# A change to a kernel

A Trainium2 kernel in raw Bass for eight cores. Each change is traced through the code before it is run; then its result is given, and at the end why.

## The inputs

From the reference program:

~~~python
D_MODEL = 1024
BATCH = 1
SEQ = 512
DEPTH = 1
CHUNK = 64
EPS = 1e-6
NEG_INF = -1e30
SSD_EXPAND = 2
D_SSD = SSD_EXPAND * D_MODEL
SSD_HEAD_DIM = 64
SSD_HEADS = D_SSD // SSD_HEAD_DIM
SSD_GROUPS = 4
SSD_STATE = 128
CONV_K = 4
CONV_DIM = D_SSD + 2 * SSD_GROUPS * SSD_STATE
ATTN_HEAD_DIM = 64
ATTN_HEADS = D_MODEL // ATTN_HEAD_DIM
ATTN_KV_HEADS = 4
ROPE_DIM = ATTN_HEAD_DIM // 4
ROPE_THETA = 500000.0
IDX_HEADS = 8
IDX_DIM = 64
DSA_MAX_TOPK = 256
QBLOCK = 128
IN_SIZES = (D_SSD, CONV_DIM, SSD_HEADS,
            ATTN_HEADS * ATTN_HEAD_DIM, ATTN_KV_HEADS * ATTN_HEAD_DIM, ATTN_KV_HEADS * ATTN_HEAD_DIM,
            IDX_HEADS * IDX_DIM, IDX_DIM, IDX_HEADS,
            D_MODEL, D_MODEL)
IN_DIM = sum(IN_SIZES)
PEER_HEADS = 8
PEER_TOPK = 16
N_KEYS = 128
N_EXPERTS = N_KEYS * N_KEYS
PEER_DKEY = 128
PEER_BLOCK = 128
kernel_name = "hybrid_ssd_dsa_peer_adaln_block"
~~~

The reference program's inputs, by name, type and shape, before any split over the cores:

~~~text
x: float32 [1, 512, 1024]
c: float32 [1, 1024]
positions: int32 [1, 512]
w_ada: float32 [1, 1024, 6144]
b_ada: float32 [1, 6144]
g_norm1: float32 [1, 1024]
g_norm2: float32 [1, 1024]
w_in: float32 [1, 1024, 9320]
conv_w: float32 [1, 4, 3072]
conv_b: float32 [1, 3072]
dt_bias: float32 [1, 32]
a_log: float32 [1, 32]
d_skip: float32 [1, 32]
g_ssd: float32 [1, 2048]
q_norm_g: float32 [1, 64]
k_norm_g: float32 [1, 64]
w_ssd_br: float32 [1, 2048, 1024]
w_attn_br: float32 [1, 1024, 1024]
w_out: float32 [1, 1024, 1024]
w_peer_q: float32 [1, 1024, 1024]
peer_subkeys: float32 [1, 8, 2, 128, 64]
peer_u: float32 [1, 16384, 1024]
peer_v: float32 [1, 16384, 1024]
~~~

## The kernel

This version passes the check below. Parts that the changes do not touch are left out, as marked.

~~~python
from contextlib import ExitStack
from itertools import islice
import numpy as np
import concourse.bass as bass
from concourse import mybir
P = 128
CORES = 8
T, D = 512, 1024
OWN = T // CORES
OWN0 = T - OWN
NT, NK = T // P, D // P
EPS = 1e-6
BIG = 1e30
SSD_H, SSD_P, SSD_G, SSD_N = 32, 64, 4, 128
D_SSD = SSD_H * SSD_P
NY = D_SSD // P
GH = SSD_H // SSD_G
NX = (D_SSD + 2 * SSD_G * SSD_N) // P
CONV_K = 4
AH, KVH, DH = 16, 4, 64
HH = AH // 2
IH = 8
# ... lines 23 to 30 left out
CW = 512
# ... lines 32 to 34 left out
THIRD = 2 * D
# ... lines 36 to 42 left out
OWN_PRODUCTS = ("z0", "z1", "gs", "ga")
# ... lines 44 to 48 left out
def unit_names():
    u = []
# ... lines 51 to 61 stand in the diff
    u += [("br_a", j) for j in range(8)] + [("br_s", j) for j in range(16)]
    u += [("out", 4 * n + j) for n, j in OUT_UNITS] + [("pq", j) for j in range(8)]
    return u
SIDE = [("br_a", 7), ("out", OUT_UNITS[0][1]), ("out", OUT_UNITS[1][1])]
ALL_UNITS = unit_names()
UNITS = [u for u in ALL_UNITS if u not in SIDE]
UNIT_AT = {n: i for i, n in enumerate(UNITS)}
VEC_ORDER = {u: i for i, u in enumerate(u for u in UNITS if u[0] == "ada0")}
ROW_ORDER = {u: i for i, u in enumerate(u for u in UNITS if u[0] == "row")}
SPLIT = {u: i for i, u in enumerate(u for u in UNITS if u[0] == "b" or u[0].startswith("xs"))}
KV_ORDER = {u: i for i, u in enumerate(u for u in UNITS if u[0] == "kv")}
PE_UNITS = [u for u in ALL_UNITS if u not in SPLIT and u not in VEC_ORDER and u not in ROW_ORDER and u not in KV_ORDER]
# ... lines 74 to 80 stand in the diff
    def __init__(self, eng, sem):
        self.eng, self.sem, self.n = eng, sem, 0
# ... lines 83 to 86 left out
    def wait(self, behind=0):
        if self.n > behind:
            self.eng.wait_ge(self.sem, self.n - behind)
def build(nc, A):
    F, R, U32, I32 = mybir.dt.float32, mybir.dt.float32r, mybir.dt.uint32, mybir.dt.int32
# ... lines 92 to 94 left out
    def at(name, shape, kb, dt=F):
        return nc.alloc_sbuf_tensor_at(name, shape, dt, offset=BASE + int(kb * KB))
    cpos = [64 * KB]
    def const(name, shape, dt=F):
        n = 4 * int(np.prod(shape[1:]))
        t = nc.alloc_sbuf_tensor_at(name, shape, dt, offset=BASE + cpos[0])
        cpos[0] += (n + 31) // 32 * 32
        assert cpos[0] <= 85 * KB, name
        return t
    hTh, hTl = at("hTh", [P, NK, T], 0, R), at("hTl", [P, NK, T], 16, R)
    ring = at("ring", [P, RING, UW], 32)
    ident, ones, tri, after = const("ident", [P, P]), const("ones", [P, P]), const("tri", [P, P]), const("after", [P, P])
    fold = const("fold", [P, P])
    eps = const("eps", [P, 1])
    iota16 = const("iota16", [P, PK])
    mod, cT = const("mod", [P, NK, 2]), const("cT", [P, NK])
    part, a1 = const("part", [P, 2, 2]), const("a1", [P, NK])
    pack = const("pack", [P, PACK_W])
    field = {n: pack[:, o:o + w] for n, o, w in PACK_AT}
# ... lines 114 to 123 stand in the diff
    side0 = nc.alloc_sbuf_tensor_at("side0", [P, UW], F, offset=BASE + cpos[0])
    dt, ad, w_small = const("dt", [P, NT, SSD_H]), const("ad", [P, NT, SSD_H]), const("w_small", [P, NK, NSMALL])
    sm = const("sm", [P, 96])
    xT = at("xT", [P, NK, T], 85)
    acc = at("acc", [P, 2, AC // 2], 133)
    cTz = at("cTz", [P, NK, 32], 143)
    xsq = at("xsq", [P, NK, T], 101)
    rms = at("rms", [P, 2, T], 149)
    xdec = at("xdec", [P, NT, CW], 85)
    btok = at("btok", [P, NT, SSD_G, SSD_N], 101)
# ... lines 134 to 140 stand in the diff
    st, xsk = at("st", [P, CW], 141), at("xsk", [P, CW], 143)
    mT = at("mT", [P, SSD_H, OWN], 149)
    kk = at("kk", [P, NT, KVH + 1, DH], 157)
    qq = at("qq", [P, HH + IH // 2, DH], 162)
    vt = at("vt", [P, NT, KVH * DH], 165)
# ... lines 146 to 155 left out
    ctok = at("ctok", [P, CW], 192)
    cacC = at("cacC", [P, SSD_G, OWN], 190)
# ... lines 158 to 160 left out
    hsq = at("hsq", [P, NT * KVH + HH, DH], 196)
    rot = at("rot", [P, 4, 32, ROT], 202)
    spl = at("spl", [P, 4, P], 141)
    rl = at("rl", [P, 4, T], 149)
    sco, work = at("sco", [P, T], 196), at("work", [P, T], 198)
# ... lines 166 to 172 stand in the diff
    x1, h2h, h2T = at("x1", [P, CW], 165), at("h2h", [P, CW], 167), at("h2T", [P, 4, P], 169)
    x1sq = at("x1sq", [P, CW], 171)
    subk = at("subk", [P, PH, NKEYS], 149)
    pq, pqT = at("pq", [P, CW], 171), at("pqT", [P, QH, P], 173)
# ... lines 177 to 190 left out
    rows = [at(f"row{i}", [P, D], kb) for i, kb in enumerate(row_kb)]
    NB, OVER_RING = len(row_kb), len(row_kb) - RING
    ctx = ExitStack()
    with ctx:
        bank = [ctx.enter_context(nc.psum_tensor(f"bank{i}", [P, 512], F)) for i in range(8)]
# ... lines 196 to 200 left out
        first_in, small_in = sem("first_in"), sem("small_in")
# ... lines 202 to 205 left out
        kv_hi, kv_lo = sem("kv_hi"), sem("kv_lo")
        late_in, row_mm, row_out, row_added = sem("late_in"), sem("row_mm"), sem("row_out"), sem("row_added")
        row_scaled, h_hi = sem("row_scaled"), sem("h_hi")
        h_lo, w_hi, w_lo = sem("h_lo"), sem("w_hi"), sem("w_lo")
        sq_done, sq_pair, ssq_done, mean_done = sem("sq_done"), sem("sq_pair"), sem("ssq_done"), sem("mean_done")
        root_done, h_ready = sem("root_done"), sem("h_ready")
        kv_done, kv_out, small_done, small_out = sem("kv_done"), sem("kv_out"), sem("small_done"), sem("small_out")
        qi_done, qi_out, q_done, q_out = sem("qi_done"), sem("qi_out"), sem("q_done"), sem("q_out")
        rope_arg, rope_done, k_ready, q_ready = sem("rope_arg"), sem("rope_done"), sem("k_ready"), sem("q_ready")
        sp_dve, sp_act, ad_done = sem("sp_dve"), sem("sp_act"), sem("ad_done")
        c_done, c_first, c_conv, c_ready = sem("c_done"), sem("c_first"), sem("c_conv"), sem("c_ready")
# ... lines 217 to 219 left out
        tp_done, tp_out = sem("tp_done"), sem("tp_out")
# ... lines 221 to 232 left out
        sc_done, sc_out = sem("sc_done"), sem("sc_out")
        idx_ready, side_in, gexp_done, dot_done = sem("idx_ready"), sem("side_in"), sem("gexp_done"), sem("dot_done")
# ... lines 235 to 241 stand in the diff
            product_done[name] = (own_done, b + 1)
        def unit(u):
            return side[SIDE.index(u)][:] if u in SIDE else ring[:, UNIT_AT[u] % RING]
        def wait_unit(eng, u):
            if u in SIDE:
                eng.wait_ge(side_in, 16 * len(SIDE))
                return
            i = UNIT_AT[u]
            eng.wait_ge(unit_in[i % RING], 16 * (i // RING + 1))
        def lo_hi(t, h):
            return t[64 * h:64 * h + 64]
        @block.sync
        def _(sp):
            sp.dma_start(cT[:], A["cT"]).then_inc(c_in, 16)
            def load(i):
                if i >= RING:
                    old = UNITS[i - RING]
                    if old in VEC_ORDER:
                        sp.wait_ge(ada_used, VEC_ORDER[old] + 1)
                    elif old in ROW_ORDER:
                        sp.wait_ge(row_added, ROW_ORDER[old] + 1)
                    elif old in KV_ORDER:
                        sp.wait_ge(kv_lo, KV_ORDER[old] + 1)
                    elif old in SPLIT:
                        sp.wait_ge(w_lo, SPLIT[old] + 1)
                    elif old in PE_ORDER:
                        sp.wait_ge(unit_used, PE_ORDER[old] + 1)
                    else:
                        sp.wait_ge(*product_done[old[0]])
                sp.dma_start(ring[:, i % RING], A["units"][i]).then_inc(unit_in[i % RING], 16)
            x3 = A["xT"].rearrange("p (k t) -> p k t", k=NK)
            for k in range(0, NK, 2):
                sp.dma_start(xT[:, k:k + 2], x3[:, k:k + 2]).then_inc(x_in[k // 2], 16)
# ... lines 275 to 299 stand in the diff
                    sp.wait_ge(cb_done, 1)
                    sp.wait_ge(w_done, 1)
                    for n, u in enumerate(SIDE):
                        sp.dma_start(side[n][:], A["side"][n]).then_inc(side_in, 16)
                if UNITS[i] == ("pq", 0):
                    sp.wait_ge(y_out, SSD_G)
                    sp.dma_start(subk[:], A["subkeys"].rearrange("p (h n) -> p h n", n=NKEYS)).then_inc(subk_in, 16)
                load(i)
            sp.wait_ge(out_made, 1)
            sp.dma_start(A["out"], outh[:]).then_inc(out_done, 16)
            sp.wait_ge(out_done, 16)
        @block.gpsimd
        def _(pool):
# ... lines 313 to 328 left out
            pool.sem_inc(consts_made, 1)
            def low_part(u):
                m = SPLIT[u]
                pool.wait_ge(w_hi, m + 1)
                pool.tensor_tensor(wlo[m % 2][:], unit(u), whi[:, m % 2].bitcast(F), ALU.subtract).then_inc(w_lo, 1)
            for u in UNITS:
                if u in SPLIT:
                    low_part(u)
                elif u in ROW_ORDER:
                    row, k = u[1] // NK, u[1] % NK
                    if k == 0:
# ... lines 340 to 344 left out
                        pool.tensor_scalar(ada[:], unit(u), cT[:, 0:1], 0.0, ALU.mult, ALU.add).then_inc(row_added, 1)
                    else:
                        pool.wait_ge(row_scaled, ROW_ORDER[u] - row)
                        pool.wait_ge(row_added, ROW_ORDER[u])
                        pool.tensor_tensor(ada[:], ada[:], unit(u), ALU.add).then_inc(row_added, 1)
# ... lines 350 to 365 left out
        def _(act):
            step = Steps(act, act_step)
            act.wait_ge(c_in, 16)
            act.activation(cT[:], cT[:], ACT.Silu).then_inc(cond_done, 1)
            for k in range(NK):
                if k % 2 == 0:
                    act.wait_ge(x_in[k // 2], 16)
                act.activation(xsq[:, k], xT[:, k], ACT.Square).then_inc(sq_done, 1)
# ... lines 374 to 376 left out
            act.activation(rms[:, 0], bank[7][:], ACT.Sqrt, scale=1.0 / D, bias=eps[:]).then_inc(root_done, 1)
            def high_part(u):
                m = SPLIT[u]
                wait_unit(act, u)
                if m >= 2:
                    act.wait_ge(tile_done, m - 1)
                elif m:
                    act.wait_ge(kv_done, NK // 2 - 1 + NT)
                else:
                    act.wait_ge(kv_done, NK // 2 - 1)
                act.activation(whi[:, m % 2], unit(u), ACT.Copy).then_inc(w_hi, 1)
            tile_unit = list(SPLIT)
            def kv_high(j):
                wait_unit(act, ("kv", j))
                if j >= 2:
                    act.wait_ge(kv_done, j - 1)
                act.activation(whi[:, j % 2], unit(("kv", j)), ACT.Copy).then_inc(kv_hi, 1)
            for n in range(NK // 2):
                act.wait_ge(ada_used, 4 * n + 4)
                act.activation(acc[:, n % 2], bank[5 + n % 2][:, 0:AC // 2], ACT.Copy).then_inc(ada_out, 1)
                act.wait_ge(mod_out, n + 1)
                for k in (2 * n, 2 * n + 1):
                    act.activation(xT[:, k], xT[:, k], ACT.Copy, scale=a1[:, k:k + 1]).then_inc(x_scaled, 1)
                if n == 0:
                    kv_high(0)
                for k in (2 * n, 2 * n + 1):
                    act.wait_ge(h_ready, k + 1)
# ... lines 404 to 423 stand in the diff
            act.wait_ge(sp_dve, 1)
            act.activation(spl[:, 0], spl[:, 1], ACT.Exp, scale=-1.0).then_inc(sp_act, 1)
# ... lines 426 to 444 stand in the diff
                if n >= 2:
                    act.wait_ge(silu_done, n - 1)
                act.activation(cacc[:, n % 2], bank[n % 2][:], ACT.Identity, scale=convw[:, m, 3:4],
                               bias=convb[:, m:m + 1]).then_inc(tile_first, 1)
                if 0 < n < len(tile_unit) - 2:
                    high_part(tile_unit[n + 2])
            def silu(n):
                act.wait_ge(conv_done, n + 1)
                if n >= 6:
                    act.wait_ge(xt_done, n - 5)
                act.activation(bT[:, n] if n < 4 else xsl[:, n % 2], cacc[:, n % 2], ACT.Silu).then_inc(silu_done, 1)
            tp_dst = [kT[:, 0], kT[:, 1], kiT[:], qT[:].rearrange("p j c -> p (j c)"), qiT[:].rearrange("p j c -> p (j c)")]
            tp_dst += [btok[:, k].rearrange("p g n -> p (g n)") for k in range(NT)]
            def tp_evac(n):
# ... lines 459 to 477 stand in the diff
                if j % NK:
                    wait_unit(act, ("row", j))
                    act.activation(unit(("row", j)), unit(("row", j)), ACT.Copy, scale=cT[:, j % NK:j % NK + 1]).then_inc(row_scaled, 1)
# ... lines 481 to 484 left out
            for h in range(2):
                act.activation(lo_hi(eacs, h), lo_hi(bank[3], h)[:, 96 + 16 * h:112 + 16 * h], ACT.Exp).then_inc(suf_exp, 1)
# ... lines 487 to 491 left out
            def state_copy(g):
# ... lines 493 to 495 left out
                act.activation(st[:], bank[5][:], ACT.Copy).then_inc(st_out, 1)
            def y_square(g):
# ... lines 498 to 501 left out
                act.activation(ysq[p0], y[p0, CW * (g % 2):CW * (g % 2) + CW], ACT.Square,
                               accum_out=sm[p0, 64 + g:65 + g]).then_inc(ysq_done, 1)
            def y_sqrt(g):
                p0 = slice(64 * (g // 2), 64 * (g // 2) + 64)
                act.wait_ge(ysq_done, g + 1)
                act.activation(sm[p0, 72 + g:73 + g], sm[p0, 64 + g:65 + g], ACT.Sqrt, scale=1.0 / CW, bias=eps[p0]).then_inc(root_done, 1)
            def y_transposed(g):
                act.wait_ge(yt_done, g + 1)
                act.activation(yT[:, 4 * g:4 * g + 4].rearrange("p j t -> p (j t)"), bank[6][:, 0:256], ACT.Copy).then_inc(yt_out, 1)
# ... lines 511 to 514 left out
            for t in range(NY):
                a = t - ATTN0
                if 0 <= a < HH:
# ... lines 518 to 520 left out
                    act.activation(pexp[:, a % 2], pm[:, a % 2], ACT.Exp, bias=sm[:, 16 + a:17 + a],
                                   accum_out=sm[:, 24 + a:25 + a]).then_inc(exp_done, 1)
                if a == HH + 1:
                    act.wait_ge(quarters_done, 1)
                    act.activation(attnT[:].rearrange("p j c -> p (j c)"), bank[4][:], ACT.Copy).then_inc(quarters_out, 1)
# ... lines 526 to 589 left out
            for s in range(SLOTS):
# ... lines 591 to 594 left out
                act.activation(place[:, s % 8], fold[:, 0:OWN], ACT.Copy, scale=coef[:, s:s + 1]).then_inc(placed, 1)
        @block.vector
        def _(dve):
            step = Steps(dve, dve_step)
            def do(ins):
                step(ins)
                step.wait()
            def normalise(k):
                step(dve.tensor_tensor(xT[:, k], xT[:, k], rms[:, 1], ALU.mult))
            def kv_low(j):
                dve.wait_ge(kv_hi, j + 1)
                dve.tensor_tensor(wlo[j % 2][:], unit(("kv", j)), whi[:, j % 2].bitcast(F), ALU.subtract).then_inc(kv_lo, 1)
            def h_tiles(n):
# ... lines 608 to 613 left out
                dve.sem_inc(mod_out, 1)
                for k in (2 * n, 2 * n + 1):
                    dve.wait_ge(x_scaled, k + 1)
                    dve.scalar_tensor_tensor(xT[:, k], mask[:], mod[:, k, 0:1], xT[:, k], ALU.mult, ALU.add).then_inc(h_ready, 1)
                if n == 0:
                    kv_low(0)
                for k in (2 * n, 2 * n + 1):
                    dve.wait_ge(h_hi, k + 1)
                    dve.tensor_tensor(hTl[:, k], xT[:, k], hTh[:, k].bitcast(F), ALU.subtract).then_inc(h_lo, 1)
            do(dve.memset(cTz[:], 0.0))
            dve.wait_ge(cond_done, 1)
            dve.tensor_copy(cTz[:, :, 0:1], cT[:].unsqueeze(2)).then_inc(cond_done, 1)
            for k in range(0, NK, 2):
                dve.wait_ge(sq_done, k + 2)
                dve.tensor_tensor(xsq[:, k], xsq[:, k], xsq[:, k + 1], ALU.add).then_inc(sq_pair, 1)
            dve.wait_ge(root_done, 1)
# ... lines 630 to 636 stand in the diff
                    normalise(2 * n + 2)
                    normalise(2 * n + 3)
                    kv_low(n + 1)
            do(dve.tensor_copy(posf[:], posi[:]))
# ... lines 641 to 655 left out
            dve.sem_inc(rope_arg, 2)
            NKH = NT * KVH
            def head_norm(blocks, c0, n, gain):
                for x3, c in blocks:
                    m = x3.shape[1]
                    step(dve.tensor_tensor(hsq[:, c:c + m], x3, x3, ALU.mult))
                step.wait()
                do(dve.tensor_reduce(sm[:, c0:c0 + n], hsq[:, c0:c0 + n], AX.X, ALU.add))
                do(dve.tensor_scalar(sm[:, c0:c0 + n], sm[:, c0:c0 + n], 1.0 / DH, EPS, ALU.mult, ALU.add))
                dve.sem_inc(mean_done, 1)
                dve.wait_ge(root_done, 2 if c0 == 0 else 3)
                do(dve.reciprocal(sm[:, c0:c0 + n], sm[:, 32 + c0:32 + c0 + n]))
                for x3, c in blocks:
                    m = x3.shape[1]
                    step(dve.tensor_tensor(x3, x3, sm[:, c:c + m].unsqueeze(2).to_broadcast([P, m, DH]), ALU.mult))
                step.wait()
                for x3, c in blocks:
                    step(dve.tensor_tensor(x3, x3, gain[:].unsqueeze(1).to_broadcast([P, x3.shape[1], DH]), ALU.mult))
                step.wait()
            def rope(blocks):
                for x3, t, r0 in blocks:
                    n = x3.shape[1]
                    cs, sn = (tab[:, t].unsqueeze(1).to_broadcast([P, n, ROT]) for tab in (cosT, sinT))
                    t1, t2 = x3[:, :, 0:ROT], x3[:, :, ROT:2 * ROT]
                    for k, (x, tab) in enumerate(((t1, cs), (t2, sn), (t2, cs), (t1, sn))):
                        step(dve.tensor_tensor(rot[:, k, r0:r0 + n], x, tab, ALU.mult))
                step.wait()
                for x3, t, r0 in blocks:
                    n = x3.shape[1]
                    step(dve.tensor_tensor(x3[:, :, 0:ROT], rot[:, 0, r0:r0 + n], rot[:, 1, r0:r0 + n], ALU.subtract))
                    step(dve.tensor_tensor(x3[:, :, ROT:2 * ROT], rot[:, 2, r0:r0 + n], rot[:, 3, r0:r0 + n], ALU.add))
                step.wait()
            dve.wait_ge(kv_out, 2 * NT)
            head_norm([(kk[:, t, 0:KVH], KVH * t) for t in range(NT)], 0, NKH, kg)
            dve.wait_ge(rope_done, 2)
            dve.wait_ge(small_out, 2)
            rope([(kk[:, t], t, (KVH + 1) * t) for t in range(NT)])
            dve.sem_inc(k_ready, 1)
# ... lines 694 to 701 left out
            dve.sem_inc(sp_dve, 1)
# ... lines 703 to 710 left out
            do(dve.scalar_tensor_tensor(ad[:], dt[:], -1.0, alog[:].unsqueeze(1).to_broadcast([P, NT, SSD_H]), ALU.mult, ALU.mult))
            step(dve.tensor_copy(adz[:, 0:NT - 1], ad[:, 0:NT - 1]))
            do(dve.tensor_copy(adz[0:64, NT - 1], ad[0:64, NT - 1]))
# ... lines 714 to 734 stand in the diff
                for k in range(1, CONV_K):
                    ins = dve.scalar_tensor_tensor(cacc[:, n % 2, k:], bank[n % 2][:, 0:T - k], convw[:, m, 3 - k:4 - k],
                                                   cacc[:, n % 2, k:], ALU.mult, ALU.add)
                    if k < CONV_K - 1:
                        do(ins)
                    else:
                        ins.then_inc(conv_done, 1)
            def index_scores():
# ... lines 743 to 749 left out
                dve.sem_inc(ixs_done, 1)
            def index_mask():
                dve.wait_ge(fold_done, 1)
                do(dve.tensor_tensor(sco[:], bank[6][:], mask[:], ALU.mult))
                dve.sem_inc(ixm_done, 1)
# ... lines 755 to 762 left out
            def select():
# ... lines 764 to 770 left out
                do(dve.tensor_scalar(eqm[:], mask[:], -1.0, BIG, ALU.add, ALU.mult))
                do(dve.tensor_tensor(mb[:], mb[:], eqm[:], ALU.min))
            def mod_row(row, b, n):
# ... lines 774 to 781 stand in the diff
            conv(3)
# ... lines 783 to 788 left out
            dve.sem_inc(w_done, 1)
            def own_pairs():
# ... lines 791 to 793 left out
                for g in range(SSD_G):
                    dve.wait_ge(seg_exp, g + 1)
                    m8 = mT[64:128, GH * g:GH * g + GH]
                    dve.tensor_tensor(m8, m8, cbm[64:128, g].unsqueeze(1).to_broadcast([64, GH, OWN]), ALU.mult).then_inc(m_done, 1)
            def state_in(n):
# ... lines 799 to 812 left out
                dve.sem_inc(xt_out, 1)
# ... lines 814 to 816 left out
            def y_in(g):
                p0, c, _ = group(g)
# ... lines 819 to 823 left out
                dve.sem_inc(y_out, 1)
                dve.wait_ge(own_out, q + 1)
                dve.tensor_tensor(y[p0, c], y[p0, c], z[p0, c], ALU.mult).then_inc(yz_done, 1)
            def y_norm(g):
                p0, c, (ss, ms, rt, rs) = group(g)
                dve.wait_ge(root_done, g + 4)
# ... lines 830 to 959 left out
        def _(pe):
# ... lines 961 to 970 left out
            def free(name, j, ins):
                ins.then_inc(product_done[name][0] if LAST[name] == (name, j) else unit_used, 1)
            def pair(name, j, units, lhs, b, width=CW):
                wait_unit(pe, (name, j))
                n = UW // (2 * width)
                w = unit((name, j)).rearrange("p (k h c) -> p k h c", k=n, h=2)
                for a in range(n):
                    k = n * (j % units) + a
# ... lines 979 to 985 stand in the diff
                for f in range(2):
# ... lines 987 to 990 left out
            def ada_group(n):
                if n >= 2:
                    pe.wait_ge(mod_out, n - 1)
                for i in range(4):
                    ada_unit(n, i)
            def mod_cols(n):
                pe.wait_ge(ada_out, n + 1)
# ... lines 998 to 1029 stand in the diff
            for t in range(NT):
                for k in range(NK):
                    ins = pe.matmul(bank[4][:, 96 * t:96 * t + 96], xT[:, k, t * P:(t + 1) * P], w_small[:, k, 0:96],
                                    start=(k == 0), stop=(k == NK - 1))
            for h in range(2):
                for k in range(NK):
# ... lines 1036 to 1052 stand in the diff
                if n == 0:
                    pe.wait_ge(h_lo, NK)
                pe.wait_ge(w_lo, n + 1)
                hi, lo = (w.rearrange("p (k c) -> p k c", k=NK) for w in (whi[:, n % 2], wlo[n % 2][:]))
                for k in range(NK):
                    for i, (w, a) in enumerate(((hi, hTh), (hi, hTl), (lo, hTh))):
                        ins = pe.matmul(bank[n % 2][:], w[:, k], a[:, k], start=(k == 0 and i == 0), stop=(k == NK - 1 and i == 2))
                ins.then_inc(tile_done, 1)
            def prep_t(n):
                o = bank[TP_BANK[n]]
                if n == 2:
                    for t in range(NT):
                        for e in range(2):
                            ins = pe.matmul(lo_hi(o, e)[:, t * P:(t + 1) * P], kk[:, t, KVH], ident[:], start=True, stop=True)
                elif n < 5:
                    for i in range((4, 4, 0, 4, 2)[n]):
                        src = kk[:, i, 2 * n:2 * n + 2] if n < 2 else qq[:, 2 * i:2 * i + 2] if n == 3 else qq[:, HH + 2 * i:HH + 2 * i + 2]
                        ins = pe.transpose(o[:, i * P:(i + 1) * P], src.rearrange("p h d -> p (h d)"), ident[:])
                else:
                    pe.wait_ge(seg_exp, n - 4)
                    for g in range(SSD_G):
# ... lines 1074 to 1105 stand in the diff
                          start=(u == 0), stop=(u == NT - 1))
            for h in range(2):
                ins = pe.matmul(lo_hi(bank[3], h)[:, 0:P], tri[64:128, 64:128], ad[64:128].rearrange("p t h -> p (t h)"),
# ... lines 1109 to 1124 left out
            def state(g):
# ... lines 1126 to 1128 left out
                else:
                    pe.wait_ge(tp_out, 9)
# ... lines 1131 to 1154 left out
            def scores(n):
                if n:
                    pe.wait_ge(pt_out, n)
                else:
                    pe.wait_ge(tp_out, 9)
# ... lines 1160 to 1168 left out
            def values(n):
                pe.wait_ge(pt_out, n + 1)
                e, j = n % 2, n // 2
                for h in range(2):
                    o = lo_hi(bank[7], h)[:, (4 * e + j) * DH:(4 * e + j + 1) * DH]
                    kv = 2 * h + e
# ... lines 1175 to 1184 left out
            for t in range(NY):
# ... lines 1186 to 1204 left out
                    x_t(t - 1)
                if t >= 7 and t % 4 == 3:
# ... lines 1207 to 1216 stand in the diff
                    else:
                        pe.wait_ge(yt_out, t // 4 - 1)
                    mod_row(ROW_TILES.index(t), 6)
                if 0 <= a < HH:
# ... lines 1221 to 1257 left out
            pe.matmul(bank[3][:, 0:1], fold[:], sm[:, 81:82], start=False, stop=True).then_inc(ss2_done, 1)
# ... lines 1259 to 1309 left out
def lay_out(inp):
    a = {k: np.asarray(v) for k, v in inp.items()}
    col = lambda v: np.ascontiguousarray(v.reshape(-1, P).T)
# ... lines 1313 to 1315 left out
    def tiles(w):
        return [w[:, P * j:P * j + P].reshape(NK, P, P).transpose(1, 0, 2).reshape(P, UW) for j in range(4)]
    def pair(lo, hi):
        width = lo.shape[1]
        n = UW // (2 * width)
        w = np.stack([lo, hi], axis=1)
        return [w[n * P * j:n * P * (j + 1)].reshape(n, P, 2, width).transpose(1, 0, 2, 3).reshape(P, UW)
                for j in range(w.shape[0] // (n * P))]
# ... lines 1324 to 1329 left out
    parts = {"kv": block(cols(C_K)), "qi": halves(cols(C_QI)), "q": halves(wq), "c": block(cols(C_C)), "b": tiles(cols(C_B)),
             "gs": halves(cols(C_G, D)), "ga": halves(cols(C_G + D, D)), "br_s": halves(a["w_ssd_br"][0]),
             "br_a": halves(a["w_attn_br"][0]), "out": [u for i in range(2) for u in pair(*(a["w_out"][0][:, c + 256 * i:c + 256 * i + 256] for c in (0, CW)))]}
# ... lines 1333 to 1336 left out
    for i in range(2):
        parts[f"z{i}"] = pair(cols(C_Z + CW * i), cols(C_Z + D + CW * i))
    w_ada = a["w_ada"][0]
    first = w_ada[:, :THIRD].reshape(4, 2, P, 2, NK // 2, 2, P).transpose(4, 0, 2, 1, 5, 3, 6)
# ... lines 1341 to 1354 stand in the diff
        "U": a["peer_u"][0], "V": a["peer_v"][0],
    }
    shared = {k: np.ascontiguousarray(v) for k, v in shared.items()}
    x, pos = a["x"][0], a["positions"][0]
    maps = []
    for c in range(CORES):
        n = OWN * (c + 1)
        window = np.zeros((T, D), x.dtype)
        window[T - n:] = x[:n]
        at = np.zeros(T, pos.dtype)
        at[T - n:] = pos[:n]
        inside = np.zeros((1, T), np.float32)
# ... lines 1367 to 1376 stand in the diff
    from concourse.bass_utils import run_bass_kernel_spmd
    maps = lay_out(inputs)
    nc = bacc.Bacc("TRN2", target_bir_lowering=False, num_devices=CORES)
    aps = {n: nc.dram_tensor(n, v.shape, mybir.dt.from_np(v.dtype), kind="ExternalInput").ap() for n, v in maps[0].items()}
# ... lines 1381 to 1385 left out
~~~

## The check

Each version is built for the chip and then run in the instruction-level simulator with its race detector on. The run must end, and the outputs must be finite and agree with the reference within bounds. A version can fail by a data race, a semaphore race, a deadlock, NaN or inf, wrong values, a read of memory that it has not written, or a refusal by the build. The simulator fills memory that was never written with NaN and refuses most reads of bytes that still belong to an earlier tile.

## Change 1, to the kernel above

~~~diff
--- before.py
+++ after.py
@@ -51,11 +51,9 @@
     for k in range(NK // 2):
         u += [("kv", k)] * (k > 0) + [("ada0", 4 * k + i) for i in range(4)] + [("kv", k)] * (k == 0)
     rows = iter([("row", j) for j in range(4 * NK)])
-    u += [("qi", j) for j in range(4)]
-    u += [("q", j) for j in range(8)] + [("c", j) for j in range(4)]
     tiles = iter([("b", j) for j in range(4)] + [(f"xs{b}", j) for b in range(SSD_G) for j in range(4)])
-    u += [next(tiles), next(tiles)]
-    u += [next(tiles), next(tiles), next(tiles), next(rows), next(tiles), next(rows)]
+    u += [("qi", j) for j in range(4)] + [next(tiles)] + [("q", j) for j in range(4)] + [next(tiles)] + [("q", j) for j in range(4, 8)]
+    u += [("c", 0), ("c", 1), next(tiles), ("c", 2), ("c", 3), next(tiles), next(tiles), next(rows), next(tiles), next(rows)]
     for t in range(NY):
         own = OWN_PRODUCTS[t // 4]
         u += list(islice(tiles, 1)) + [(own, 2 * (t % 4)), (own, 2 * (t % 4) + 1)] + list(islice(rows, 2))
@@ -74,7 +72,7 @@
 LAST = {u[0]: u for u in PE_UNITS}
 PE_ORDER = {u: i for i, u in enumerate(u for u in PE_UNITS if LAST[u[0]] != u)}
 PACK = (("b_ada", 2 * NK), ("g1", NK), ("conv_w", NX * CONV_K), ("conv_b", NX), ("dt_bias", SSD_H), ("a_log", SSD_H),
-        ("d_skip", SSD_H), ("q_g", DH), ("k_g", DH), ("mask_t", NT), ("pos", NT + 1))
+        ("d_skip", SSD_H), ("q_g", DH), ("k_g", DH), ("mask_t", NT), ("pos", NT + 1), ("mask", T))
 PACK_AT = [(n, sum(w for _, w in PACK[:i]), w) for i, (n, w) in enumerate(PACK)]
 PACK_W = sum(w for _, w in PACK)
 class Steps:
@@ -114,10 +112,10 @@
     bada, g1 = field["b_ada"].rearrange("p (k i) -> p k i", i=2), field["g1"]
     convw, convb = field["conv_w"].rearrange("p (m k) -> p m k", k=CONV_K), field["conv_b"]
     dtb, alog, dskip, qg, kg = (field[n] for n in ("dt_bias", "a_log", "d_skip", "q_g", "k_g"))
-    maskt, posi = field["mask_t"], field["pos"].bitcast(I32)
+    maskt, mask, posi = field["mask_t"], field["mask"], field["pos"].bitcast(I32)
     gssd = const("gssd", [P, D_SSD // 2])
     posf = const("posf", [P, NT + 1])
-    mask, own_h = const("mask", [P, T]), const("own_h", [P, NK, OWN])
+    h_last = const("h_last", [P, NK, P])
     cosT, sinT = const("cosT", [P, NT + 1, ROT]), const("sinT", [P, NT + 1, ROT])
     wS, eacs = const("wS", [P, NT, SSD_H]), const("eacs", [P, SSD_H // 2])
     wi = const("wi", [P, IH // 2])
@@ -134,7 +132,8 @@
     bT = at("bT", [P, SSD_G, T], 109)
     cacc, xsl = at("cacc", [P, 2, T], 93), at("xsl", [P, 2, T], 97)
     yT = at("yT", [P, NY, OWN], 125)
-    gt1, sh2 = at("gt1", [P, CW], 129), at("sh2", [P, CW], 131)
+    rows1 = at("rows1", [P, 2, CW], 129)
+    gt1, sh2 = rows1[:, 0], rows1[:, 1]
     whi = at("whi", [P, 2, UW], 117, R)
     wlo = [at("wlo0", [P, UW], 137, R), at("wlo1", [P, UW], 145, R)]
     ada = at("ada", [P, UW], 133)
@@ -166,7 +165,8 @@
     selm, eqm, cum = at("selm", [P, T], 200), at("eqm", [P, T], 202), at("cum", [P, T], 204)
     pm, pexp, pts = at("pm", [P, 2, T], 196), at("pexp", [P, 2, T], 200), at("pts", [P, 2, NT, P], 109)
     ytmp, ysq = at("ytmp", [P, CW], 204), at("ysq", [P, CW], 204)
-    sc2, gt2, g2, xh = (at(n, [P, CW], 157 + 2 * i) for i, n in enumerate(("sc2", "gt2", "g2", "xh")))
+    rows2 = at("rows2", [P, 4, CW], 157)
+    sc2, gt2, g2, xh = (rows2[:, i] for i in range(4))
     attnT = at("attnT", [P, 4, P], 194)
     side = [at("side1", [P, UW], 175), side0, at("side2", [P, UW], 113)]
     mg, mgt, mgT = at("mg", [P, CW], 173), at("mgt", [P, CW], 175), at("mgT", [P, 4, P], 178)
@@ -235,7 +235,7 @@
         gelu_done, coef_done = sem("gelu_done"), sem("coef_done")
         placed, row_used, out_made, out_done = sem("placed"), sem("row_used"), sem("out_made"), sem("out_done")
         block = ctx.enter_context(nc.Block())
-        N_FIRST, N_LATE = 2, 13
+        N_LATE = 3
         product_done = {"qi": (qi_done, 1), "q": (q_done, 1), "c": (c_done, 1),
                         "br_s": (brs_done, 1), "br_a": (bra_done, 1), "out": (o_done, 1)}
         for b, name in enumerate(OWN_PRODUCTS):
@@ -275,25 +275,16 @@
             for i in range(4):
                 load(i)
             sp.dma_start(pack[:], A["pack"]).then_inc(first_in, 16)
-            sp.dma_start(mask[:], A["mask"].partition_broadcast(P)).then_inc(first_in, 16)
-            early = UNIT_AT["kv", 3] + 1
+            early = UNIT_AT["ada0", 2 * NK - 1] + 1
             for i in range(4, early):
                 load(i)
             sp.dma_start(w_small[:], A["w_small"].rearrange("p (k c) -> p k c", k=NK)).then_inc(small_in, 16)
-            def half_rows(t, n, r, done):
-                for h in range(2):
-                    sp.dma_start(lo_hi(t, h), A[n][2 * r + h:2 * r + h + 1, :].partition_broadcast(64)).then_inc(done, 16)
             for i in range(early, len(UNITS)):
-                if UNITS[i] == ("c", 0):
-                    half_rows(gssd, "g_ssd", 0, late_in)
-                    half_rows(gt1, "b_rows", 0, late_in)
-                    half_rows(sh2, "b_rows", 1, late_in)
-                if UNITS[i] == ("xs1", 1):
+                if UNITS[i] == ("z0", 0):
                     sp.wait_ge(tp_out, 5)
-                    half_rows(sc2, "b_rows", 2, late_in)
-                    half_rows(gt2, "b_rows", 3, late_in)
-                    half_rows(g2, "g2", 0, late_in)
-                    sp.dma_start(xh[:], A["xh"]).then_inc(late_in, 16)
+                    sp.dma_start(gssd[:], A["g_ssd"]).then_inc(late_in, 16)
+                    sp.dma_start(rows1[:], A["rows1"].rearrange("p (r c) -> p r c", r=2)).then_inc(late_in, 16)
+                    sp.dma_start(rows2[:], A["rows2"].rearrange("p (r c) -> p r c", r=4)).then_inc(late_in, 16)
                 if UNITS[i] == ("xs2", 0):
                     sp.wait_ge(tp_out, 9)
                     sp.wait_ge(ix_done, 4)
@@ -404,20 +395,22 @@
                     act.activation(hTh[:, k], xT[:, k], ACT.Copy).then_inc(h_hi, 1)
                 if n + 1 < NK // 2:
                     kv_high(n + 1)
-            act.activation(own_h[:], xT[:, :, OWN0:], ACT.Copy).then_inc(h_hi, 1)
-            act.wait_ge(rope_arg, 2)
-            act.activation(cosT[:], cosT[:], ACT.Sin).then_inc(rope_done, 1)
-            act.activation(sinT[:], sinT[:], ACT.Sin).then_inc(rope_done, 1)
+            act.activation(h_last[:], xT[:, :, T - P:], ACT.Copy).then_inc(h_hi, 1)
+            high_part(tile_unit[0])
             for t in range(NT):
                 act.wait_ge(kv_done, NK // 2 + t)
                 act.activation(kk[:, t, 0:KVH].rearrange("p h d -> p (h d)"), bank[t][:, 0:256], ACT.Copy).then_inc(kv_out, 1)
                 act.activation(vt[:, t], bank[t][:, 256:512], ACT.Copy).then_inc(kv_out, 1)
+            high_part(tile_unit[1])
+            act.wait_ge(rope_arg, 2)
+            act.activation(cosT[:], cosT[:], ACT.Sin).then_inc(rope_done, 1)
+            act.activation(sinT[:], sinT[:], ACT.Sin).then_inc(rope_done, 1)
+            act.wait_ge(mean_done, 1)
+            act.activation(sm[:, 32:48], sm[:, 0:16], ACT.Sqrt).then_inc(root_done, 1)
             sm4 = bank[4][:, 0:NT * 96].rearrange("p (t c) -> p t c", t=NT)
             act.wait_ge(small_done, 1)
+            act.activation(kk[:, :, KVH], sm4[:, :, SSD_H:96], ACT.Copy).then_inc(small_out, 1)
             act.activation(dt[:], sm4[:, :, 0:SSD_H], ACT.Copy).then_inc(small_out, 1)
-            act.activation(kk[:, :, KVH], sm4[:, :, SSD_H:96], ACT.Copy).then_inc(small_out, 1)
-            act.wait_ge(mean_done, 1)
-            act.activation(sm[:, 32:48], sm[:, 0:16], ACT.Sqrt).then_inc(root_done, 1)
             act.wait_ge(qi_done, 1)
             act.activation(qq[:, HH:].rearrange("p h d -> p (h d)"), bank[5][:, 0:256], ACT.Copy).then_inc(qi_out, 1)
             act.activation(wi[:], bank[5][:, 256:260], ACT.Copy, scale=float(IH ** -0.5)).then_inc(qi_out, 1)
@@ -426,19 +419,6 @@
             act.activation(alog[:], alog[:], ACT.Exp).then_inc(sp_act, 1)
             act.wait_ge(sp_dve, 2)
             act.activation(spl[:, 2], spl[:, 2], ACT.Ln).then_inc(sp_act, 1)
-            act.wait_ge(q_done, 1)
-            act.activation(qq[:, 0:HH].rearrange("p h d -> p (h d)"), bank[6][:], ACT.Copy).then_inc(q_out, 1)
-            act.wait_ge(c_done, 1)
-            act.activation(ctok[:], bank[1][:], ACT.Copy).then_inc(c_first, 1)
-            act.wait_ge(mean_done, 2)
-            act.activation(sm[:, 48:56], sm[:, 16:24], ACT.Sqrt).then_inc(root_done, 1)
-            high_part(tile_unit[0])
-            high_part(tile_unit[1])
-            act.wait_ge(c_done, 2)
-            for f in range(SSD_G):
-                m = NX - SSD_G + f
-                act.activation(cacC[:, f], bank[7][:, f * P + 64:f * P + P], ACT.Identity, scale=convw[:, m, 3:4],
-                               bias=convb[:, m:m + 1]).then_inc(c_first, 1)
             def first_tap(n):
                 m = NY + n if n < 4 else n - 4
                 act.wait_ge(tile_done, n + 1)
@@ -459,19 +439,32 @@
                 act.wait_ge(tp_done, n + 1)
                 w = 256 if n == 4 else 512
                 act.activation(tp_dst[n], bank[TP_BANK[n]][:, 0:w], ACT.Copy).then_inc(tp_out, 1)
+            first_tap(0)
+            high_part(tile_unit[2])
             for n in range(3):
                 tp_evac(n)
+            act.wait_ge(q_done, 1)
+            act.activation(qq[:, 0:HH].rearrange("p h d -> p (h d)"), bank[6][:], ACT.Copy).then_inc(q_out, 1)
+            act.wait_ge(mean_done, 2)
+            act.activation(sm[:, 48:56], sm[:, 16:24], ACT.Sqrt).then_inc(root_done, 1)
+            first_tap(1)
+            act.wait_ge(c_done, 1)
+            act.activation(ctok[:], bank[3][:], ACT.Copy).then_inc(c_first, 1)
+            tp_evac(3)
+            tp_evac(4)
+            act.wait_ge(c_done, 2)
+            for f in range(SSD_G):
+                m = NX - SSD_G + f
+                act.activation(cacC[:, f], bank[7][:, f * P + 64:f * P + P], ACT.Identity, scale=convw[:, m, 3:4],
+                               bias=convb[:, m:m + 1]).then_inc(c_first, 1)
+            silu(0)
+            silu(1)
             act.wait_ge(c_conv, SSD_G)
             act.activation(cC[:], cacC[:], ACT.Silu).then_inc(c_ready, 1)
-            first_tap(0)
-            tp_evac(3)
-            tp_evac(4)
-            high_part(tile_unit[2])
-            silu(0)
             for n in range(4):
                 act.wait_ge(ix_done, n + 1)
                 act.activation(rl[:, n], bank[2 + n][:], ACT.Relu, scale=DH ** -0.5).then_inc(rl_done, 1)
-            for n in range(1, 4):
+            for n in range(2, 4):
                 first_tap(n)
                 silu(n)
             def scaled_row(j):
@@ -630,7 +623,7 @@
             do(dve.reciprocal(rms[:, 1], rms[:, 0]))
             normalise(0)
             normalise(1)
-            dve.wait_ge(first_in, 16 * N_FIRST)
+            dve.wait_ge(first_in, 16)
             for n in range(NK // 2):
                 h_tiles(n)
                 if n + 1 < NK // 2:
@@ -714,21 +707,6 @@
             dve.sem_inc(ad_done, 1)
             dve.tensor_tensor(rr[64:128], tri[64:128, 64:128].unsqueeze(1).to_broadcast([64, SSD_H, OWN]),
                               ad[64:128, 3].unsqueeze(2).to_broadcast([64, SSD_H, OWN]), ALU.mult).then_inc(ad_done, 1)
-            dve.wait_ge(q_out, 1)
-            head_norm([(qq[:, 0:HH], NKH)], NKH, HH, qg)
-            dve.wait_ge(qi_out, 2)
-            rope([(qq[:], NT, (KVH + 1) * NT)])
-            dve.sem_inc(q_ready, 1)
-            for f in range(SSD_G):
-                m = NX - SSD_G + f
-                dve.wait_ge(c_first, 1 + SSD_G)
-                for k in range(1, CONV_K):
-                    ins = dve.scalar_tensor_tensor(cacC[:, f], bank[7][:, f * P + 64 - k:f * P + P - k],
-                                                   convw[:, m, 3 - k:4 - k], cacC[:, f], ALU.mult, ALU.add)
-                    if k < CONV_K - 1:
-                        do(ins)
-                    else:
-                        ins.then_inc(c_conv, 1)
             def conv(n):
                 m = NY + n if n < 4 else n - 4
                 dve.wait_ge(tile_first, n + 1)
@@ -774,8 +752,23 @@
                 dve.wait_ge(row_mm, n)
                 dve.tensor_tensor(row[:], bank[b][:], row[:], ALU.add).then_inc(row_out, 1)
             conv(0)
+            dve.wait_ge(q_out, 1)
+            head_norm([(qq[:, 0:HH], NKH)], NKH, HH, qg)
+            dve.wait_ge(qi_out, 2)
+            rope([(qq[:], NT, (KVH + 1) * NT)])
+            dve.sem_inc(q_ready, 1)
+            conv(1)
+            for f in range(SSD_G):
+                m = NX - SSD_G + f
+                dve.wait_ge(c_first, 1 + SSD_G)
+                for k in range(1, CONV_K):
+                    ins = dve.scalar_tensor_tensor(cacC[:, f], bank[7][:, f * P + 64 - k:f * P + P - k],
+                                                   convw[:, m, 3 - k:4 - k], cacC[:, f], ALU.mult, ALU.add)
+                    if k < CONV_K - 1:
+                        do(ins)
+                    else:
+                        ins.then_inc(c_conv, 1)
             index_scores()
-            conv(1)
             conv(2)
             index_mask()
             top_rounds(0, 2)
@@ -979,7 +972,7 @@
                     for h in range(2):
                         ins = pe.matmul(lo_hi(b, h)[:, 0:width], lhs(k), w[:, a, h], start=(k == 0), stop=(k == n * units - 1))
                 free(name, j, ins)
-            own = lambda k: xT[:, k, OWN0:T]
+            own = lambda k: h_last[:, k, P - OWN:]
             def ada_unit(n, i):
                 wait_unit(pe, ("ada0", 4 * n + i))
                 w = unit(("ada0", 4 * n + i)).rearrange("p (f k c) -> p f k c", f=2, k=2)
@@ -998,32 +991,42 @@
                 for i in range(2):
                     ins = pe.transpose(bank[5 + n % 2][:, AC // 2 + i * P:AC // 2 + i * P + P], acc[:, n % 2, i * P:i * P + P], ident[:])
                 ins.then_inc(mod_mm, 1)
-            def kv(k, ts):
+            def kv(k, passes):
                 j = k // 2
                 hi, lo = (w.rearrange("p (k c) -> p k c", k=2)[:, k % 2] for w in (whi[:, j % 2], wlo[j % 2][:]))
-                pe.wait_ge(h_lo, k + 1)
-                pe.wait_ge(kv_lo, j + 1)
-                for t in ts:
-                    c = slice(t * P, t * P + P)
-                    for i, (a, w) in enumerate(((hTh, hi), (hTh, lo), (hTl, hi))):
-                        ins = pe.matmul(bank[t][:], a[:, k, c], w, start=(k == 0 and i == 0), stop=(k == NK - 1 and i == 2))
-                    if k == NK - 1:
-                        ins.then_inc(kv_done, 1)
+                pe.wait_ge(kv_hi, j + 1)
+                pe.wait_ge(h_hi, k + 1)
+                for i in passes:
+                    a, w = ((hTh, hi), (hTh, lo), (hTl, hi))[i]
+                    if i == 2:
+                        pe.wait_ge(h_lo, k + 1)
+                    elif i == 1:
+                        pe.wait_ge(kv_lo, j + 1)
+                    for t in range(NT):
+                        ins = pe.matmul(bank[t][:], a[:, k, t * P:(t + 1) * P], w, start=(k == 0 and i == 0), stop=(k == NK - 1 and i == 2))
+                        if k == NK - 1 and i == 2:
+                            ins.then_inc(kv_done, 1)
                 return ins
             pe.wait_ge(cond_done, 2)
             ada_group(0)
             mod_cols(0)
-            for n in range(NK // 2):
-                kv(2 * n, range(NT))
+            kv(0, range(3))
+            ada_group(1)
+            kv(1, (0,))
+            mod_cols(1)
+            kv(1, (1, 2)).then_inc(kv_done, 1)
+            for n in range(1, NK // 2):
                 if n + 1 < NK // 2:
                     ada_group(n + 1)
-                ins = kv(2 * n + 1, (0, 1))
+                kv(2 * n, (0,))
                 if n + 1 < NK // 2:
                     mod_cols(n + 1)
-                ins = kv(2 * n + 1, (2, 3))
-                if n < NK // 2 - 1:
+                kv(2 * n, (1, 2))
+                ins = kv(2 * n + 1, range(3))
+                if n + 1 < NK // 2:
                     ins.then_inc(kv_done, 1)
             pe.wait_ge(mod_out, NK // 2)
+            pe.wait_ge(h_hi, NK + 1)
             for j in range(4):
                 pair("qi", j, 4, own, bank[5], 256)
             pe.wait_ge(small_in, 16)
@@ -1036,17 +1039,6 @@
                     ins = pe.matmul(lo_hi(bank[5], h)[:, 256:260], own(k), w_small[:, k, 96 + 4 * h:100 + 4 * h],
                                     start=(k == 0), stop=(k == NK - 1))
             ins.then_inc(small_done, 1)
-            for j in range(8):
-                pair("q", j, 8, own, bank[6])
-            pe.wait_ge(root_done, 1)
-            pe.wait_ge(kv_out, 4)
-            for j in range(NK // 2):
-                wait_unit(pe, ("c", j))
-                w = unit(("c", j)).rearrange("p (k c) -> p k c", k=2)
-                for a in range(2):
-                    k = 2 * j + a
-                    ins = pe.matmul(bank[1][:], xT[:, k, T - P:T], w[:, a], start=(k == 0), stop=(k == NK - 1))
-                free("c", j, ins)
             def tile(n):
                 if n >= 2:
                     pe.wait_ge(conv_done, n - 1)
@@ -1074,32 +1066,43 @@
                         ins = pe.transpose(o[:, g * P:(g + 1) * P], bT[:, g, (n - 5) * P:(n - 4) * P], ident[:])
                 ins.then_inc(tp_done, 1)
             pe.wait_ge(kv_out, 2 * NT)
+            tile(0)
             pe.wait_ge(small_out, 2)
             pe.wait_ge(k_ready, 1)
             for n in range(3):
                 prep_t(n)
+            for j in range(8):
+                pair("q", j, 8, own, bank[6])
+            tile(1)
+            pe.wait_ge(tp_out, 2)
+            for j in range(NK // 2):
+                wait_unit(pe, ("c", j))
+                w = unit(("c", j)).rearrange("p (k c) -> p k c", k=2)
+                for a in range(2):
+                    k = 2 * j + a
+                    ins = pe.matmul(bank[3][:], h_last[:, k], w[:, a], start=(k == 0), stop=(k == NK - 1))
+                free("c", j, ins)
+            pe.wait_ge(q_ready, 1)
+            pe.wait_ge(qi_out, 2)
+            prep_t(3)
+            prep_t(4)
+            pe.wait_ge(root_done, 1)
             pe.wait_ge(c_first, 1)
             for f in range(SSD_G):
                 ins = pe.transpose(bank[7][:, f * P:(f + 1) * P], ctok[:, f * P:(f + 1) * P], ident[:])
             ins.then_inc(c_done, 1)
-            tile(0)
-            pe.wait_ge(q_ready, 1)
-            pe.wait_ge(qi_out, 2)
-            prep_t(3)
-            prep_t(4)
+            tile(2)
             pe.wait_ge(tp_out, 5)
             for n in range(4):
                 e = slice(64 * (n % 2), 64 * (n % 2) + 64)
                 for h in range(2):
                     ins = pe.matmul(lo_hi(bank[2 + n], h), qiT[e, n // 2, 64 * h:64 * h + 64], kiT[e], start=True, stop=True)
                 ins.then_inc(ix_done, 1)
-            tile(1)
+            tile(3)
             pe.wait_ge(c_conv, SSD_G)
             pe.wait_ge(rl_done, 4)
-            tile(2)
             pe.wait_ge(ixs_done, 1)
             pe.matmul(bank[6][:], fold[:], sco[:], start=True, stop=True).then_inc(fold_done, 1)
-            tile(3)
             pe.wait_ge(ad_done, 1)
             for u in range(NT):
                 pe.matmul(bank[2][:, 0:P], (ones if u else after)[:], adz[:, u:u + NT].rearrange("p t h -> p (t h)"),
@@ -1207,10 +1210,8 @@
                     y_t((t - 7) // 4)
                 if t and t % 4 == 0:
                     pe.wait_ge(own_out, t // 4)
-                if t == 0:
-                    pe.wait_ge(h_hi, NK + 1)
                 for j in (2 * (t % 4), 2 * (t % 4) + 1):
-                    pair(OWN_PRODUCTS[t // 4], j, 8, lambda k: own_h[:, k], bank[3])
+                    pair(OWN_PRODUCTS[t // 4], j, 8, own, bank[3])
                 if t in ROW_TILES:
                     if t == ROW_TILES[0]:
                         pe.wait_ge(tp_out, 9)
@@ -1341,14 +1342,15 @@
     parts["ada0"] = [first[n, i].reshape(P, UW) for n in range(NK // 2) for i in range(4)]
     parts["row"] = [w_ada[P * k:P * k + P, THIRD + UW * i:THIRD + UW * i + UW] for i in range(4) for k in range(NK)]
     small = np.concatenate([cols(C_DT, SSD_H), cols(C_KI, DH), cols(C_WI, IH)], axis=1)
+    by_half = lambda v: np.repeat(v.reshape(2, -1), OWN, axis=0)
+    b_rows = a["b_ada"][0, THIRD:].reshape(4, D)
     wide = lambda v: np.broadcast_to(v.reshape(1, -1), (P, v.size))
     packed = {
         "b_ada": a["b_ada"][0, :THIRD].reshape(2, NK, P).transpose(2, 1, 0).reshape(P, 2 * NK), "g1": col(a["g_norm1"][0]),
         "conv_w": a["conv_w"][0].reshape(CONV_K, NX, P).transpose(2, 1, 0).reshape(P, NX * CONV_K), "conv_b": col(a["conv_b"][0]),
         "dt_bias": wide(a["dt_bias"]), "a_log": wide(a["a_log"]), "d_skip": wide(a["d_skip"]), "q_g": wide(a["q_norm_g"]), "k_g": wide(a["k_norm_g"])}
     shared = {
-        "cT": col(a["c"][0]), "b_rows": a["b_ada"][0, THIRD:].reshape(8, CW), "g2": a["g_norm2"].reshape(2, CW),
-        "g_ssd": a["g_ssd"].reshape(2, D_SSD // 2),
+        "cT": col(a["c"][0]), "g_ssd": by_half(a["g_ssd"]), "rows1": np.concatenate([by_half(b_rows[i]) for i in (0, 1)], axis=1),
         "w_small": small.reshape(NK, P, NSMALL).transpose(1, 0, 2).reshape(P, NK * NSMALL),
         "units": np.stack([parts[n][j] for n, j in UNITS]), "side": np.stack([parts[n][j] for n, j in SIDE]),
         "subkeys": a["peer_subkeys"][0].transpose(1, 3, 0, 2).reshape(P, PH * NKEYS),
@@ -1367,10 +1369,10 @@
         inside[:, T - n:] = 1
         own = np.concatenate([at[OWN0:], at[OWN0:]])
         half = x[n - OWN:n].reshape(OWN, 2, CW).transpose(1, 0, 2).reshape(P, CW)
-        maps.append({**shared, "xh": np.ascontiguousarray(half), "xT": np.ascontiguousarray(window.T.reshape(NK, P, T).transpose(1, 0, 2).reshape(P, NK * T)),
-                     "pack": np.ascontiguousarray(np.concatenate([packed[n] if n in packed else col(inside[0]) if n == "mask_t" else
-                                                                  np.concatenate([col(at), own[:, None]], axis=1).view(np.float32) for n, _ in PACK], axis=1)),
-                     "mask": inside})
+        late = np.concatenate([by_half(b_rows[2]), by_half(b_rows[3]), by_half(a["g_norm2"]), half], axis=1)
+        maps.append({**shared, "rows2": np.ascontiguousarray(late), "xT": np.ascontiguousarray(window.T.reshape(NK, P, T).transpose(1, 0, 2).reshape(P, NK * T)),
+                     "pack": np.ascontiguousarray(np.concatenate([packed[n] if n in packed else col(inside[0]) if n == "mask_t" else wide(inside) if n == "mask" else
+                                                                  np.concatenate([col(at), own[:, None]], axis=1).view(np.float32) for n, _ in PACK], axis=1))})
     return maps
 def kernel(**inputs):
     import concourse.bacc as bacc
~~~

### Trace

1. The diff, hunk by hunk.
 - `unit_names`: b tiles are interleaved with q and c units. Six tiles and two rows still precede the `NY` loop.
 - `PACK`: gains `("mask", T)`.
 - Consts: `mask` becomes a view of `pack`; `own_h` becomes `h_last` [P,8,128].
 - `rows1` at 129 and `rows2` at 157 replace six separate tensors. `N_LATE` becomes 3.
 - SP: one pack DMA, a later `w_small`, late loads at `("z0", 0)`.
 - ACT: h_last copy, `high_part` 0 and 1 earlier, and first_tap, tp_evac and silu reordered.
 - DVE: `first_in` 16; q norm/rope and C conv move between conv(0) and index_scores.
 - PE: `kv` split into passes; tile/prep/q/c reordered; c in bank 3; `own` reads `h_last`.
 - Host: `by_half`, `rows1`, `rows2`, mask in pack.

2. Space in the const region, in bytes. The five [P,P] tensors are 2560. eps, iota16, mod, cT, part and a1 (taking PK as 16) add 32+64+64+32+32+32 = 256. pack is 377+512 = 889 words, 3556, rounded to 3584. gssd 4096, posf 32, h_last 4096, cosT and sinT 320 (ROT 8), wS 512, eacs 64, wi 32. That is 15552, where `side0` starts. dt and ad add 1024, w_small (104 columns) 3328, sm 384: 20288. The limit is 21·1024 = 21504. side0 ends at 19648, before sm at 19904. It fits.

3. Host layout. `by_half(g_ssd)` is 2×1024 repeated 64 times, [128,1024], matching gssd. `b_rows[i]` is 1024 wide, so each half is 512: rows1 is [128,1024] and rows2 is [128,2048], in the order sc2, gt2, g2, xh. The old row indices 2r+h give the same halves. `wide(inside)` is evaluated after `inside[:, T - n:] = 1`, and mask is last in PACK. Values agree.

4. First loads. Is mask written before its first read? It arrives with pack, and DVE waits `first_in` 16 before `h_tiles`. The pack DMA is issued after four ring loads, before any load that waits on consumption. Closed for the printed readers.

5. kv passes. For k=0 pass 0 starts banks 0–3; the other passes accumulate; the stop is at k=7, i=2. `kv_done`: `kv(1, (1, 2)).then_inc` gives 1, n=1 gives 2, n=2 gives 3, n=3 adds none, and the four t at k=7 give 4..7. ACT waits `NK // 2 + t` = 4..7 and agrees. Pass 0 needs `kv_hi`, `h_hi`; pass 1 needs `kv_lo`; pass 2 needs `h_lo`. Each operand's writer is covered.

6. Can the ada/kv weave deadlock? PE reaches kv(2,(0,)) needing h_hi 3, so mod_out 2, so mod_cols(1), which it has already issued. ACT's kv_high(2) needs kv_done 1, from kv(1). mod_cols(2) needs ada_out 3, after kv_high(2) and ada_group(2), both earlier. The next trip has the same shape: mod_cols(3) needs kv_high(3), so kv_done 2, from kv(3). No cycle. The slot `wlo[0]` rewritten by kv_low(2) follows kv_hi 3, hence kv_done 1.

7. Early `high_part`. m=0 waits kv_done 3: kv units 0 to 2 are finished, so whi[0] and wlo[0] are free. m=1 waits 7, after unit 3. m=2 and m=3 wait tile_done 1 and 2. The Pool low part follows w_hi. Closed.

8. Ring, RING = 8 (32 KiB in 4 KiB slots). Indices: qi 20–23, b0 24, q0–3 25–28, b1 29, q4–7 30–33, c0 34, c1 35, b2 36, c2 37, c3 38, b3 39, xs0_0 40, row 41, xs0_1 42, row 43, xs0_2 44, z0 45. ACT's `high_part(1)` needs load 29, after qi1; load 28 needs qi0. PE runs qi after h_hi 9, which ACT has already given. b2 (36) needs q3. PE reaches q after small_out 2 and k_ready, which ACT's earlier instructions serve. b3 (39) needs q5, and load 37 needs w_lo 2. Neither needs c. PE consumes qi, q, c in PE_ORDER order, so the unit_used counts hold.

9. SP stops at z0 for `tp_out` 5. That needs prep_t(4), c0–c3 and, through first_tap(1)'s `high_part`, b3, all loaded by index 39. Tile(2) follows on PE. No cycle. rows2 occupies 157–165, over kk (157–162) and qq (162–165). All five transposes of kk and qq have been read and evacuated at tp_out 5, and the earlier DVE and ACT writers lead through k_ready, q_ready and small_out. rows1 at 129–133 meets yT's end at 129 and ada's start at 133 without overlap.

10. Does `first_tap(0)` overwrite xT? cacc (93–97) lies on xT k=4 and 5. The late readers of xT are the small matmuls, since q, qi and c now use `h_last`. ACT passes `small_done` 1 before first_tap(0), and tile(0)'s `h_lo` wait covers the hTl subtraction. This is where the h_last copy matters, and it closes. h_last's own read is on ACT, and PE waits `h_hi` NK+1 before using it.

11. PSUM. tile(0) in bank 0 and tile(1) in bank 1 follow kv_out 8. c in bank 3 follows kv_out 8 and `tp_out` 2. TP_BANK is left out; the new wait fits TP_BANK[1] = 3, while preps 3 and 4 wait only q_ready and qi_out, which fits banks 6 and 5. Bank 3 is read to ctok and `c_first` 1 is waited before ix writes bank 3. Bank 7 gets C transposes after root_done 1; ACT reads it, then DVE after c_first 5. The Trainium skill's PSUM page makes even two readers in one bank and quadrant a collision, and that wait separates them. tile(2) waits conv_done 1, tile(3) conv_done 2.

12. Main order across engines. ACT: first_tap(0), high 2, evac 0–2, q_out, mean_done 2, first_tap(1), ctok, evac 3 and 4, c_done 2. DVE: conv(0) (tile_first 1), q_out, norm (mean_done 2, root_done 3), rope, q_ready, conv(1), C conv. ACT's mean_done 2 needs only conv(0) and q_out. PE's q_ready needs root_done 3, already issued before ACT waits c_done 1. silu(1) needs conv(1), which needs tile_first 2. c_conv needs c_first 5, given before the silus. ix then needs tp_out 5 and tile(2) needs w_lo 3; tile_first 3 follows the rl evacuations, and conv(2) follows index_scores. tile(3) precedes the ixs_done wait and needs only conv_done 2 and w_lo 4. first_tap(2) reuses cacc[0] after silu_done 1. No cycle.

13. Semaphores. late_in receives three DMAs, 48 = 16·N_LATE. Its waits are in left-out lines, as are any other uses of own_h or N_FIRST. root_done values 1, 2, 3 keep their order. small_out's two increments swapped, yet the printed DVE and PE waits ask for 2.

14. Weighing. No printed line gives a fault. The riskiest new access is `cacc` written over xT while projections are still running; it is closed by `h_last` feeding q and c, together with `act.wait_ge(small_done, 1)`. Next is the bank 3 reuse, closed by `tp_out` 2 and `c_first` 1. The remaining doubt sits in unprinted addresses, TP_BANK and late_in waits. A pass is expected.

Verdict before the run: it passes the check (chance of passing: 82 in 100).

### Result

The version passed the check. It also gave the right result on a Trainium2 chip.

## Why change 1 passed

A near version failed with a data race:

~~~text
PsumBankConflict: PSUM bank conflict (core 0): PE WRITE(bank5) and the earlier Activation READ(bank5) both use PSUM bank 5, partitions 0-31, and nothing orders them: the earlier instruction is Activation instruction #49 and engine PE is only synchronized with Activation instructions through #35.
Prior Instruction I-1271 : ACT Activation wait:S[qi_done]>=1 out=[dt.float32@qq_97_set+512:[[768, 128], [1, 256]]] in=[dt.float32@bank5_set:[[512, 128], [1, 256]], 0, 1, 0] func=ActivationFunctionType.Copy  update:S[qi_out]++1
[cut]
~~~

From that version to this one (the hunks that bear on the fault; 6 others are left out):

~~~diff
--- before.py
+++ after.py
@@ -406,6 +406,4 @@
             act.activation(cosT[:], cosT[:], ACT.Sin).then_inc(rope_done, 1)
             act.activation(sinT[:], sinT[:], ACT.Sin).then_inc(rope_done, 1)
-            act.wait_ge(qi_done, 1)
-            act.activation(qq[:, HH:].rearrange("p h d -> p (h d)"), bank[5][:, 0:256], ACT.Copy).then_inc(qi_out, 1)
             act.wait_ge(mean_done, 1)
             act.activation(sm[:, 32:48], sm[:, 0:16], ACT.Sqrt).then_inc(root_done, 1)
@@ -414,4 +412,6 @@
             act.activation(kk[:, :, KVH], sm4[:, :, SSD_H:96], ACT.Copy).then_inc(small_out, 1)
             act.activation(dt[:], sm4[:, :, 0:SSD_H], ACT.Copy).then_inc(small_out, 1)
+            act.wait_ge(qi_done, 1)
+            act.activation(qq[:, HH:].rearrange("p h d -> p (h d)"), bank[5][:, 0:256], ACT.Copy).then_inc(qi_out, 1)
             act.activation(wi[:], bank[5][:, 256:260], ACT.Copy, scale=float(IH ** -0.5)).then_inc(qi_out, 1)
             act.wait_ge(sp_dve, 1)
~~~

The tightest place is bank 5. PE writes the qi product into columns 0:256, which raises `qi_done`, and then the `w_small` product into `lo_hi(bank[5], h)[:, 256:260]`, which ends in `small_done`. An evacuation released by `qi_done` alone may still be running when those later writes begin.

The near version did this. Its `act.wait_ge(qi_done, 1)` and `qq[:, HH:]` copy stood above the `mean_done` sqrt. The message pairs that ACT read with a PE write of bank 5 on partitions 0-31. The PE instruction is unnamed, but in the printed PE order the only bank 5 writes after `qi_done` and before `pe.wait_ge(kv_out, 2 * NT)` are the small matmuls, and h = 0 covers partitions 0-31. PE is ordered only through ACT #35, while the read is #49; had PE passed the `kv_out` wait, it would be ordered with the later kk and vt copies as well.

In the passing version, as before the change, the copy follows `act.wait_ge(small_done, 1)`, so both products are complete before ACT reads. The next PE writes that the printed lines place in bank 5, the index scores, come after `pe.wait_ge(qi_out, 2)`; TP_BANK, which places the transposes, is left out.

The deciding rule is in the PSUM skill page and the message: bank and quadrant count, not columns, so disjoint columns 0:256 and 256:260 still collide. The page measures such PE-write and ScalarE-read pairs as errors on trn2; the near version's chip run is not shown. Moving q and c to `h_last` is a separate part of change 1, which this message does not test.

The trace in hindsight. The forecast rested on steps 5 to 12, chiefly 10 and 11. Step 11 covers bank 5 only at `qi_out`, for preps 3 and 4; it never sets the qi evacuation against the small matmuls that write the same bank, and step 10 uses `small_done` only for xT. The real risk was thus left unexamined, though its closing line was quoted. Step 2 assumed PK and ROT, step 8 inferred RING as 8, and step 11 guessed TP_BANK; those lines are left out, as are the late_in waits of step 13. The simulator pass and the correct chip result settle these doubts for this version as a whole, without confirming each guess.

To carry over. When evacuations on ACT are reordered, list every matmul that still writes the same PSUM bank and quadrant, whatever its columns, and check that the read waits for the last of them, not just for its own product, or that the later writes wait for the read.
